# A change to a kernel

A Trainium2 kernel in raw Bass. Each change is traced through the code before it is run; then its result is given, and at the end why.

## The inputs

From the reference program:

~~~python
D_MODEL = 1024
BATCH = 1
SEQ = 512
DEPTH = 2
HEAD_DIM = 64
ROT_DIM = HEAD_DIM // 4
ROPE_THETA = 500000.0
A_HEADS = (D_MODEL // 2) // (2 * HEAD_DIM)
B_HEADS = (D_MODEL // 2) // HEAD_DIM
KV_LORA = D_MODEL // 4
IDX_HEADS = 4
IDX_DIM = 64
TOPK_MAX = 256
QBLOCK = 128
C_WIDTH = D_MODEL // 2
CONV_W = 3
POOL_WINDOWS = (2, 4, 8, 16)
POOL_WIDTH = D_MODEL // 2
POOL_GROUP = POOL_WIDTH // len(POOL_WINDOWS)
MEM_LEN = 256
X_HEADS = 4
X_HEAD_DIM = D_MODEL // 8
D_FF = 4 * D_MODEL
EPS = 1e-6
N_EVEN = (DEPTH + 1) // 2
N_ODD = DEPTH // 2
EVEN_SPLITS = (A_HEADS * 2 * HEAD_DIM, A_HEADS * 2 * HEAD_DIM, A_HEADS * 2 * HEAD_DIM,
               B_HEADS * HEAD_DIM, KV_LORA, IDX_HEADS * IDX_DIM, IDX_DIM, IDX_HEADS)
EVEN_IN = sum(EVEN_SPLITS)
ODD_SPLITS = (C_WIDTH, C_WIDTH, C_WIDTH, POOL_WIDTH)
ODD_IN = sum(ODD_SPLITS)
DEPTH_2 = 1
MIX_WIDTH = D_MODEL
MLSTM_WIDTH = MIX_WIDTH // 2
ATTN_WIDTH = MIX_WIDTH - MLSTM_WIDTH
MLSTM_HEADS = 4
MLSTM_QKV_BLOCK = 4
def setup_inputs(seed=0):
    out = dict(first_inputs(seed))
    for name, value in second_inputs(seed + 1).items():
        if name != "x":
            out[name + "_2"] = value
    return out
def setup_inputs(seed=0):
    import zlib
    import numpy as np
    out = dict(_drawn_inputs(seed))
    spreads = {}
    factors = {'g_xattn': 8.0,
     'g_mem': 5.953,
     'gq_x': 8.0,
     'gk_x': 8.0,
     'g_kv_b': 5.274,
     'gq_b': 8.0,
     'gk_b': 7.635,
     'g_kidx': 3.253,
     'pool_scale': 3.425,
     'b_ada_2': 6.75,
     'norm1_g_2': 8.0,
     'conv_b_2': 8.0,
     'b_igate_2': 171.256,
     'b_fgate_2': 3.873,
     'mlstm_norm_g_2': 64.0,
     'mlstm_skip_2': 8.0,
     'q_norm_g_2': 8.0,
     'k_norm_g_2': 8.0,
     'rel_bias_2': 8.0,
     'norm2_g_2': 8.0,
     'b_router_2': 22.88}
    for name, (base, spread) in spreads.items():
        noise = np.random.default_rng([zlib.crc32(name.encode()), seed]).standard_normal(out[name].shape)
        drawn = base * np.exp(spread * noise) if base else spread * noise
        out[name] = jnp.asarray(drawn.astype(out[name].dtype))
    for name, factor in factors.items():
        out[name] = (out[name] * factor).astype(out[name].dtype)
    return out
~~~

## The kernel

This version passes the check below. Parts that the changes do not touch are left out, as marked.

~~~python
from contextlib import ExitStack
import numpy as np
import concourse.bass as bass
from concourse import mybir
F32 = mybir.dt.float32
I32 = mybir.dt.int32
ACT = mybir.ActivationFunctionType
ALU = mybir.AluOpType
AX = mybir.AxisListType
P = 128
SEQ = 512
NT = SEQ // P
D = 1024
# ... lines 14 to 23 left out
FE = 2048
# ... lines 25 to 28 left out
    def up(self):
        self.g.totals[self.name] += 1
        return self.sem
    def at(self, n):
        return self.sem, self.base + n
# ... lines 34 to 51 left out
        self.psum = ctx.enter_context(nc.psum_tensor("banks", [P, 8, BANK], F32))
# ... lines 53 to 56 left out
    def counter(self, name):
        return Counter(self, name)
# ... lines 59 to 136 left out
def add_and_turn(g, act, gain, arrived):
# ... lines 138 to 144 left out
    added, turned, moved_v, moved_a = (g.counter(s) for s in ("x_added", "x_turned", "x_moved_v", "x_moved_a"))
    with ExitStack() as ctx:
# ... lines 147 to 152 left out
        def _(pe):
            def turn(t):
                pe.wait_ge(*added.at(NT + t + 1))
                if t >= 2:
                    pe.wait_ge(*moved_v.at(t - 1))
                    pe.wait_ge(*moved_a.at(t - 1))
                for k in range(KD):
                    mm = nc.tensor.transpose(g.psum[:, 2 * (t % 2) + k // 4, (k % 4) * P:(k % 4) * P + P],
                                             g.x[:, t, k * P:k * P + P], g.ident[:])
                mm.then_inc(turned.up(), 1)
# ... lines 163 to 177 left out
        def _(dve):
            def move(t):
                dve.wait_ge(*turned.at(t + 1))
                for half in range(2 if t == NT - 1 else 1):
                    ins = nc.vector.tensor_tensor(g.hT[:, 4 * half:4 * half + 4, t * P:t * P + P],
                                                  g.psum[:, 2 * (t % 2) + half, :].rearrange("p (k s) -> p k s", k=4),
                                                  gain[:, 4 * half:4 * half + 4].unsqueeze(2).to_broadcast([P, 4, P]),
                                                  ALU.mult)
                ins.then_inc(moved_v.up(), 1)
# ... lines 187 to 195 left out
        def _(act_eng):
# ... lines 197 to 200 left out
            def move(t):
                act_eng.wait_ge(*turned.at(t + 1))
                for k in range(4, KD):
                    ins = nc.scalar.activation(g.hT[:, k, t * P:t * P + P],
                                               g.psum[:, 2 * (t % 2) + 1, (k - 4) * P:(k - 4) * P + P], ACT.Copy,
                                               scale=gain[:, k:k + 1])
                ins.then_inc(moved_a.up(), 1)
# ... lines 208 to 227 left out
        self.summed, self.mixed, self.early_done, self.late_done, self.added = (g.counter("fold_" + n) for n in (
            "summed", "mixed", "early", "late", "added"))
# ... lines 230 to 241 left out
        bank = self.g.psum[:, self.BANK_OF[name], :]
# ... lines 243 to 303 left out
    def add(self, dve, p, names, scale=None):
# ... lines 305 to 325 left out
def fold_and_turn(g, act, gain, per, entry, scale=None, order=None):
    nc = g.nc
    turned, moved_v, moved_a = (g.counter(s) for s in ("x_turned", "x_moved_v", "x_moved_a"))
    at = g.taken
    with ExitStack() as ctx:
# ... lines 331 to 337 left out
        def _(pe):
            def turn(t, half, bank):
                pe.wait_ge(*fold.ready(t))
                for k in range(4):
                    mm = nc.tensor.transpose(g.psum[:, bank, k * P:k * P + P],
                                             g.x[:, t, (4 * half + k) * P:(4 * half + k + 1) * P], g.ident[:])
                mm.then_inc(turned.up(), 1)
            def unit(n):
                if n:
                    pe.wait_ge(*moved_a.at(n))
# ... lines 348 to 360 left out
            pe.wait_ge(*moved_a.at(4))
# ... lines 362 to 367 left out
        def _(dve):
            def move(t, bank):
                dve.wait_ge(*turned.at(2 * t + 1))
                nc.vector.tensor_tensor(g.hT[:, 0:4, t * P:t * P + P],
                                        g.psum[:, bank, :].rearrange("p (k s) -> p k s", k=4),
                                        gain[:, 0:4].unsqueeze(2).to_broadcast([P, 4, P]),
                                        ALU.mult).then_inc(moved_v.up(), 1)
# ... lines 375 to 394 left out
        def _(act_eng):
# ... lines 396 to 399 left out
            def move(t, half, bank):
                act_eng.wait_ge(*turned.at(2 * t + half + 1))
                for k in range(4):
                    ka = 4 * half + k
                    ins = nc.scalar.activation(g.hT[:, ka, t * P:t * P + P], g.psum[:, bank, k * P:k * P + P],
                                               ACT.Copy, scale=gain[:, ka:ka + 1])
                ins.then_inc(moved_a.up(), 1)
# ... lines 407 to 414 left out
def attend_steps(g, name, steps, probs, keyed, scale, lag, entry, rows=None, beside=None):
    nc = g.nc
    S, B = len(steps), 4
    ops = []
    for s, step in enumerate(steps):
        if step["opens"]:
            ops.append([])
        ops[-1].append(s)
# ... lines 423 to 425 left out
    s_scores, s_peak, s_probs, s_mixed, s_turned, s_out, s_read, s_copied_a, s_copied_v = (g.counter(n) for n in (
        "scores", "peak", "probs", "mixed", "turned", "out", "out_read", "moved_a", "moved_v"))
    s_joined, s_squared, s_scaled, s_rows_turned = (g.counter(n) for n in ("joined", "squared", "scaled", "x_turned"))
    s_rows_a, s_rows_v = g.counter("rows_moved_a"), g.counter("rows_moved_v")
    by_dve = [st["apart"] and s % 2 for s, st in enumerate(steps)]
    def wait_copied(eng, s, e):
        n = sum(by_dve[:s + 1])
        if e and by_dve[s]:
# ... lines 434 to 439 stand in the diff
        at = 0 if step["apart"] else (s - ops[op_of[s]][0]) * P
        return (keyed[op_of[s] % 2][:, e, 0:n, at:at + P],
                g.psum[:, 4 + e, 0:step["nk"]].rearrange("p (j q) -> p j q", q=P))
    with ExitStack() as ctx:
# ... lines 444 to 455 left out
        def _(pe):
            def scores(s):
# ... lines 458 to 464 left out
            def turn(s):
                step = steps[s]
                if step["apart"]:
                    pe.wait_ge(*s_probs.at(s + 1))
                else:
                    pe.wait_ge(*s_mixed.at(mixed_before[s]))
                for e in range(2):
                    if s:
                        wait_copied(pe, s - 1, e)
                    for j in range(step["nk"] // P):
                        mm = nc.tensor.transpose(g.psum[:, 4 + e, j * P:j * P + P], probs[:, s % B, e, j * P:j * P + P],
                                                 g.ident[:])
                    mm.then_inc(s_turned.up(), 1)
            def values(v):
                step = steps[ops[v][-1]]
                if beside and v == 1:
                    pe.wait_ge(*beside["moved"])
# ... lines 482 to 496 left out
                            mm = nc.tensor.matmul(g.psum[64 * e:64 * e + 64, 6 + v % 2, a:2 * P], step["v"][e][j],
                                                  held[:, e, j, a:2 * P], start=(j == 0), stop=(j == n - 1))
# ... lines 499 to 510 stand in the diff
                    pe.wait_ge(*s_peak.at(S))
                    pe.wait_ge(*s_scaled.at(NT))
                    for c in range(4):
                        for i in range(NT):
                            mm = nc.tensor.transpose(g.psum[:, c, i * P:i * P + P], rows["x"][:, i, c * P:c * P + P],
                                                     g.ident[:])
                        mm.then_inc(s_rows_turned.up(), 1)
        @block.vector
        def _(dve):
            v_ = nc.vector
            def peak(s):
                step = steps[s]
# ... lines 523 to 528 stand in the diff
                    ins = v_.tensor_tensor_reduce(probs[:, s % B, e, 0:step["nk"]],
                                                  g.psum[:, (s % 2) * 2 + e, 0:step["nk"]], step["bias"][e], -scale,
                                                  -NEG * 10, ALU.add, ALU.min, st[:, s % 8, 1, e:e + 1])
                ins.then_inc(s_peak.up(), 1)
            def mix(s):
# ... lines 534 to 541 left out
                ins.then_inc(s_mixed.up(), 1)
# ... lines 543 to 547 left out
            def finish(v):
                step = steps[ops[v][-1]]
                ps = g.psum[:, 6 + v % 2, :]
                if not step["apart"]:
                    dve.wait_ge(*s_out.at(v + 1))
                    v_.tensor_copy(step["out"], ps[:, 0:2 * P]).then_inc(s_read.up(), 1)
                    return
                r = st[:, v % 8, 3, :]
                dve.wait_ge(*s_probs.at(v + 1))
                g.vlink(v_.reciprocal(r, st[:, v % 8, 2, :]))
                g.vlink(v_.tensor_tensor(r, r, signs, ALU.mult))
                dve.wait_ge(*s_out.at(v + 1))
                g.vlink(v_.tensor_scalar(step["out"], ps[:, 0:P], r[:, 0:1], None, ALU.mult))
                v_.scalar_tensor_tensor(step["out"], ps[:, P:2 * P], r[:, 1:2], step["out"], ALU.mult,
                                        ALU.add).then_inc(s_read.up(), 1)
# ... lines 563 to 574 left out
            if rows:
                v_.memset(signs[:, 0:1], 1.0)
                v_.tensor_copy(signs[:, 1:2], g.neg_lam[:])
                g.vlink(v_.scalar_tensor_tensor(gains[:, 0:P], g.ident[:], rows["factor"], rows["gain"], ALU.mult,
                                                ALU.mult))
                v_.tensor_reduce(gain_col, gains[:, 0:P], AX.X, ALU.add).then_inc(s_joined.up(), 1)
# ... lines 581 to 588 stand in the diff
                    finish(last_of[s - lag - 2])
                if rows:
                    if s == apart + lag + 3:
# ... lines 592 to 598 left out
        def _(act):
# ... lines 600 to 607 left out
            def copy_turned(s, e):
# ... lines 609 to 611 left out
                if beside and s == ops[1][0] and e == 0:
                    act.wait_ge(*beside["free"])
                o, i = into(s, e)
                nc.scalar.activation(o, i, ACT.Copy).then_inc(s_copied_a.up(), 1)
            def square(v):
                act.wait_ge(*s_read.at(v + 1))
                if v:
                    act.wait_ge(*s_squared.at(v))
                h, i = divmod(v, NT)
                nc.scalar.activation(gains[:, 0:P], steps[v]["out"], ACT.Square,
# ... lines 622 to 636 stand in the diff
                for c in (0, 1):
                    act.wait_ge(*s_rows_turned.at(c + 1))
                    nc.scalar.activation(rows["out"][:, c, :], g.psum[:, c, :], ACT.Copy, scale=gain_col).then_inc(
                        s_rows_a.up(), 1)
        if beside:
            @block.gpsimd
            def _(pool):
                beside["pool"](pool)
COLS = dict(g_mix=0, g_xattn=16, g_mem=32, g_mlp=48, conv_w=64, pool_scale=76, conv_w_2=80, conv_b_2=100, norm1_g_2=104,
            norm2_g_2=112, mlstm_norm_g_2=120, mlstm_skip_2=124, q_norm_g_2=128, k_norm_g_2=129)
COL_SPLIT, COL_ROWS = 104, 130
ROW_GAINS = (("gq_a", 64), ("gk_a", 64), ("gq_b", 64), ("gk_b", 64), ("g_kidx", 64), ("g_sub_a", 128), ("g_kv_b", 256),
             ("gq_x", 256), ("gk_x", 256))
COL_VECTORS = tuple(COLS)
# ... lines 651 to 655 left out
    g.hT = g.sb("hT", [P, KD, SEQ])
    g.ident = g.sb("ident", [P, P])
    g.causal = g.sb("causal", [P, SEQ])
    g.zero = g.sb("zero", [P, 1])
    g.cols = g.sb("cols", [P, COL_ROWS])
# ... lines 661 to 663 left out
    g.row_stats = g.sb("row_stats", [P, 5, NT])
# ... lines 665 to 667 left out
    at = 0
# ... lines 669 to 673 left out
def opening(g, keys, kw, cq, spare):
# ... lines 675 to 685 left out
    made, zeroed, reduced, expo, dist_done, dist_added, cols_turned = (g.counter(n) for n in (
        "made", "zeroed", "reduced", "expo", "dist_done", "dist_added", "cols_turned"))
    turned, mem_squared, x_squared, krow_v, krow_a, key_squared, keyed = (g.counter(n) for n in (
        "turned", "mem_squared", "x_squared", "krow_v", "krow_a", "key_squared", "keyed"))
    scaled, x_scaled = g.counter("mem_scaled"), g.counter("x_scaled")
    free = {"v": g.counter("free_v"), "a": g.counter("free_a")}
    g.opening_free, g.row_stored, g.made = free, dist_written, made
# ... lines 693 to 703 left out
    moved = [u for u, un in enumerate(units) if un[0] not in ("kv", "in")]
# ... lines 705 to 709 left out
    with ExitStack() as ctx:
# ... lines 711 to 714 left out
        ang, turns, rest = (g.sb(n, [P, NT, 8], ctx=ctx) for n in ("angle", "turns", "rest"))
# ... lines 716 to 721 left out
        both = g.sb("key_gains", [P, 2, P], ctx=ctx)
# ... lines 723 to 728 left out
        def scale(kind, j):
# ... lines 730 to 821 left out
        def _(dve):
            v = nc.vector
            def evacuate(u):
                kind, i, j = units[u]
                wait_source(dve, u)
                src = source(u)
# ... lines 828 to 907 left out
        def _(act):
            def evacuate(u):
                kind, i, j = units[u]
                wait_source(act, u)
                src = source(u)
# ... lines 913 to 993 left out
    q_moved, squared, summed, sums_read, scored, peaked = (g.counter(n) for n in (
        "q_moved", "squared", "summed", "sums_read", "scored", "peaked"))
    exped, normed, turned, moved_v, moved_a, valued, y_moved = (g.counter(n) for n in (
        "exped", "normed", "turned", "moved_v", "moved_a", "valued", "y_moved"))
# ... lines 998 to 1038 left out
            def turn(h):
                if h:
                    pe.wait_ge(*moved_v.at(h))
                    pe.wait_ge(*moved_a.at(h))
                for i in range(NT):
                    pe.wait_ge(*normed.at(NT * h + i + 1))
                    for j in range(2):
                        mm = nc.tensor.transpose(g.psum[:, 4 + j, i * P:i * P + P],
                                                 probs[:, h % 2, i, j * P:j * P + P], g.ident[:])
                mm.then_inc(turned.up(), 1)
# ... lines 1049 to 1106 left out
            def move(h):
                dve.wait_ge(*turned.at(h + 1))
                if h >= 2:
                    dve.wait_ge(*valued.at(h - 1))
                nc.vector.tensor_copy(pT[:, h % 2, 0, :], g.psum[:, 4, :]).then_inc(moved_v.up(), 1)
# ... lines 1112 to 1146 left out
            def move(h):
                act.wait_ge(*turned.at(h + 1))
                if h >= 2:
                    act.wait_ge(*valued.at(h - 1))
                nc.scalar.activation(pT[:, h % 2, 1, :], g.psum[:, 5, :], ACT.Copy).then_inc(moved_a.up(), 1)
# ... lines 1152 to 1171 left out
def up_folded(g, u, t1, t2, t4, beside=None):
# ... lines 1173 to 1181 left out
    tokens, mixed, early_done, late_done, copied = (g.counter("fold_" + s) for s in (
        "summed", "mixed", "early", "late", "added"))
# ... lines 1184 to 1191 left out
    def part(b, r, a):
        return u[:, 4 * b + 2 * r:4 * b + 2 * r + 2, a * half:a * half + half]
# ... lines 1194 to 1344 left out
    return dict(pe=down_pe, dve=down_dve, built=built.at(6 * n))
# ... lines 1346 to 1356 left out
def index_select(g, dve, relued, read, wi, bias, scratch, small, topk=P):
# ... lines 1358 to 1382 left out
    tt, ts, stt = nc.vector.tensor_tensor, nc.vector.tensor_scalar, nc.vector.scalar_tensor_tensor
    step(lambda i: tt(isc[i], isc[i], g.causal[:, (NT - 1 - i) * P:SEQ], ALU.add))
    for r8 in range(topk // 8):
        src = work if r8 else isc
# ... lines 1387 to 1422 left out
    free = {e: g.counter("ei_free_" + e) for e in "va"}
# ... lines 1424 to 1429 left out
    turns = {"iT": [(ckT[:, k, :], [cq[:, i, k * P:k * P + P] for i in range(NT)]) for k in range(2)] +
                   [(qiT[:, k, :], [cq[:, i, 256 + k * P:256 + k * P + P] for i in range(NT)]) for k in range(2)] +
                   [(kiT[:], [ki2[:, i, :] for i in range(NT)])]}
# ... lines 1433 to 1482 left out
        def turn(name):
            for c, (out, _) in enumerate(turns[name]):
                if who[where[name, c]] == "v":
                    wait_done(dve, (name, c))
                    v.tensor_copy(out, g.psum[:, where[name, c] % 8, :]).then_inc(free["v"].up(), 1)
# ... lines 1488 to 1575 left out
        bias = g.sb("e_bias", [P, 1152], ctx=ctx)
# ... lines 1577 to 1619 left out
def odd_mixer(g):
# ... lines 1621 to 1630 left out
    tokens, mixed, early_done, late_done, copied = (g.counter("fold_" + s) for s in (
        "summed", "mixed", "early", "late", "added"))
    fold_v, fold_a, fold_squares = g.counter("x_moved_v").total(), g.counter("x_moved_a").total(), g.act_n
    opened, built, scaled, convolved, written, joined = (g.counter(s) for s in (
        "x_added", "x_turned", "x_moved_v", "probs", "freed_a", "joined"))
# ... lines 1636 to 1640 left out
    with ExitStack() as ctx:
        yT = g.sb("o_yT", [P, KD, SEQ], ctx=ctx)
        with ExitStack() as c2:
# ... lines 1644 to 1656 left out
            def part(b, r, a):
                return into[b][:, 2 * r:2 * r + 2, a * half:a * half + half]
# ... lines 1659 to 1856 left out
            def _(act):
# ... lines 1858 to 1867 left out
                for m in range(NT):
                    act.wait_ge(*mixed_pool.at(m + 1))
                    at = COLS["pool_scale"] + m
                    nc.scalar.activation(yT[:, 4 + m, :], g.psum[:, pool_banks[m], :], ACT.Copy,
                                         scale=g.cols[:, at:at + 1]).then_inc(written.up(), 1)
# ... lines 1873 to 1902 left out
def joined(inputs):
    def row(names):
        return np.concatenate([np.asarray(inputs[n], np.float32).reshape(-1) for n in names])
    cols = [np.asarray(inputs[n], np.float32).reshape(-1) for n in COL_VECTORS]
    cols = np.concatenate([np.tile(c, 2) if c.size < P else c for c in cols]).reshape(COL_ROWS, P)
    return {"col_vectors": cols,
            "row_vectors": row([n for n, _ in ROW_GAINS])[None], "lambda_vectors": row(LAMBDAS)[None]}
def modulation_parts(g, arena, mod):
# ... lines 1911 to 1913 left out
    silued, added = g.counter("c_silu"), g.counter("mod_added")
# ... lines 1915 to 1918 left out
    rows = t["w_ada_2"][0].rearrange("(k p) n -> p k n", p=P)
# ... lines 1920 to 1950 left out
def second_inputs(g, u, mod, aq, head_sums, square, diag, st, sums, turned_parts, entry):
# ... lines 1952 to 1959 left out
    columns, columns_read, columns_summed, gates, gates_v, gates_a = (g.counter(n) for n in (
# ... lines 1961 to 1963 left out
    squared, scaled, turned, moved_v, moved_a, aq_squared, aq_read, aq_moved = (g.counter(n) for n in (
        "squared", "scaled", "turned", "moved_v", "moved_a", "aq_squared", "aq_read", "aq_moved"))
    parts = (0, 1, 3, 4)
    rows = [(2, 0), (2, 1), (5, 0), (5, 1)]
# ... lines 1968 to 1976 left out
    def _(pe):
# ... lines 1978 to 1989 left out
        def turn(t, half, bank):
            pe.wait_ge(*scaled.at(t + 1))
            for k in range(4):
                ka = 4 * half + k
                mm = nc.tensor.matmul(g.psum[:, bank, k * P:k * P + P], g.x[:, t, ka * P:ka * P + P], diag[:, t, :],
                                      start=True, stop=True)
            mm.then_inc(turned.up(), 1)
# ... lines 1997 to 2037 left out
    def _(dve):
        v = nc.vector
        def norm(t):
# ... lines 2041 to 2044 left out
            for i in (t, t + 1):
                v.tensor_scalar(diag[:, i, :], g.ident[:], rstd[:, i:i + 1], None, ALU.mult).then_inc(scaled.up(), 1)
        def move(t, bank):
            dve.wait_ge(*turned.at(2 * t + 1))
            for k in range(4):
                ins = v.tensor_scalar(g.hT[:, k, t * P:t * P + P], g.psum[:, bank, k * P:k * P + P],
                                      g.modc[:, 1, k:k + 1], g.modc[:, 0, k:k + 1], ALU.mult, ALU.add)
            ins.then_inc(moved_v.up(), 1)
# ... lines 2053 to 2072 left out
        for i in (0, 2):
            dve.wait_ge(*gates.at(i + 1))
# ... lines 2075 to 2103 left out
    def _(act):
        for i in (1, 3):
            act.wait_ge(*gates.at(i + 1))
            nc.scalar.activation(row(i), g.psum[:, 3 + i, :], ACT.Copy).then_inc(gates_a.up(), 1)
        def squares(t):
# ... lines 2109 to 2111 left out
            nc.scalar.activation(square, g.x[:, t, :], ACT.Square, accum_out=total[:, t:t + 1]).then_inc(
                squared.up(), 1)
        def move(t, half, bank):
            act.wait_ge(*turned.at(2 * t + half + 1))
            for k in range(4):
                ka = 4 * half + k
                ins = nc.scalar.activation(g.hT[:, ka, t * P:t * P + P], g.psum[:, bank, k * P:k * P + P],
                                           ACT.Identity, bias=g.modc[:, 0, ka:ka + 1], scale=g.modc[:, 1, ka:ka + 1])
            ins.then_inc(moved_a.up(), 1)
# ... lines 2121 to 2131 left out
        for m in range(NT):
# ... lines 2133 to 2135 left out
            nc.scalar.activation(square[:, (m % 2) * BANK:(m % 2) * BANK + BANK], g.psum[:, 3 + m, :],
                                 ACT.Square).then_inc(aq_squared.up(), 1)
            nc.scalar.activation(aq[:, m, :], g.psum[:, 3 + m, :], ACT.Copy).then_inc(aq_moved.up(), 1)
    return aq_moved
def mixed_inputs(g, arena, part, oT, xcT, aq, ak, av, qkT, hr, head_sums, bias, bias_landed, aq_moved):
    nc, t = g.nc, g.t
    down_done = g.tiles - NT
    xmT, w1, vx = part(10240, 4, SEQ), part(12288, NT, SEQ), part(14336, NT, 4, P + 1)
# ... lines 2144 to 2155 stand in the diff
    qT, kT = qkT[:, 0:4, :], qkT[:, 4:8, :]
    w = [xmT, w1]
    scan = [(h, d) for h in range(4) for d in range(2)]
    N = len(scan)
    first = g.taken
    base = {}
    for name in ("xm", "o", "ak", "av"):
        base[name] = g.tiles
        g.tiles += NT
        g.done_at.append(g.tiles)
    g.taken = first + 4
    group = {n: first + i for i, n in enumerate(("xm", "o", "ak", "av"))}
    gates_landed, blocks_landed = g.sem("gates_landed"), g.sem("blocks_landed")
    zeroed, packed, gated, logf, lned, scanned, gates_turned, gates_moved, built = (g.counter(n) for n in (
        "zeroed", "packed", "gated", "logf", "lned", "scanned", "gates_turned", "gates_moved", "built"))
    xm_moved, summed, silued, made, q_moved, k_moved, v_moved, o_moved, skipped = (g.counter(n) for n in (
        "xm_moved", "summed", "silued", "made", "q_moved", "k_moved", "v_moved", "o_moved", "skipped"))
# ... lines 2173 to 2179 stand in the diff
        return g.psum[:, 5:7, :].rearrange("p b (t c) -> p b t c", t=2)[:, :, :, c0:c1]
    block = g.block
    @block.sync
    def _(sp):
# ... lines 2184 to 2188 left out
        with nc.allow_non_contiguous_dma(reason="four biases of four bytes each"):
            for i, (name, d) in enumerate((("b_igate_2", 0), ("b_igate_2", 1), ("b_fgate_2", 0), ("b_fgate_2", 1))):
                sp.dma_start(gate_bias[32 * i:32 * i + 4, :],
# ... lines 2192 to 2201 stand in the diff
        for i in range(3):
            for h in range(4):
                o = w_diag[:, i, h].rearrange("p (b j) -> p b j", j=4)
                src = w_blk[:, i, h].unsqueeze(1).to_broadcast([P, 32, 4])
                g.plink(nc.gpsimd.affine_select(out=o, in_=src, compare_op=ALU.is_ge, fill=0.0, base=0,
# ... lines 2207 to 2209 left out
        for s in range(4 * N):
# ... lines 2211 to 2217 left out
    def _(pe):
# ... lines 2219 to 2227 left out
        def blocks(h):
            for what in range(3):
# ... lines 2230 to 2242 left out
                mm.then_inc(made.up(), 1)
        def numerator(n):
            h, d = scan[n]
            pe.wait_ge(*s_mask.at(4 * n + 4))
            if n >= 1:
                pe.wait_ge(*s_fin.at(n))
            for tt in range(NT):
                js = range(0, tt + 1) if d == 0 else range(tt, NT)
                o = numbers(0, P + 1)[:, tt // 2, tt % 2, :]
                for j in js:
                    mm = nc.tensor.matmul(o, w[n % 2][:, j, tt * P:tt * P + P], vx[:, j, h, :], start=(j == js[0]),
                                          stop=(j == js[-1]))
            mm.then_inc(s_num.up(), 1)
# ... lines 2256 to 2264 left out
        mm.then_inc(gated.up(), 1)
# ... lines 2266 to 2283 left out
        pe.wait_ge(*o_moved.at(1))
        across("o", ws, 3, 5)
        for n, (h, d) in enumerate(scan):
# ... lines 2287 to 2308 left out
            else:
                pe.wait_ge(*o_moved.at(3))
# ... lines 2311 to 2314 left out
            if n == 1:
                pe.wait_ge(*o_moved.at(4))
            if n:
                numerator(n - 1)
        def turn(i):
            x, c = turns[i]
            if x is hr:
                pe.wait_ge(*h_scaled.at(c + 1))
            if i == 0:
                pe.wait_ge(*filled.at(N))
            elif i == 1:
# ... lines 2326 to 2341 stand in the diff
        q_gain, k_gain = (g.cols[:, COLS[n]:COLS[n] + 1] for n in ("q_norm_g_2", "k_norm_g_2"))
        v.tensor_tensor(gain, q_gain, k_gain, ALU.mult).then_inc(gain_made.up(), 1)
        g.vlink(v.memset(wp, 0.0))
# ... lines 2345 to 2350 left out
        for m in range(4):
            x, c = xmT[:, m, :], xcT[:, m, :]
            taps = [g.cols[:, COLS["conv_w_2"] + 4 * j + m:COLS["conv_w_2"] + 4 * j + m + 1] for j in range(5)]
# ... lines 2354 to 2361 left out
            ins.then_inc(summed.up(), 1)
        dve.wait_ge(*gated.at(1))
# ... lines 2364 to 2384 left out
        for h in range(4):
            u = 3 * h + 1
            dve.wait_ge(*made.at(u + 1))
# ... lines 2388 to 2390 left out
        at = g.psum[:, 4, 0:256].rearrange("p (t d x) -> p t d x", d=2, x=32)[:, :, :, 0:4]
# ... lines 2392 to 2402 left out
        def weigh(s):
# ... lines 2404 to 2408 left out
            if n >= 2:
                dve.wait_ge(*s_num.at(n - 1))
            v.tensor_tensor(w[n % 2][:, j, p:z], e[:, s % 2, p:z], g.psum[:, j, p:z], ALU.mult).then_inc(s_w.up(), 1)
        def finish(n):
            h, d = scan[n]
            dve.wait_ge(*s_num.at(n + 1))
            sums = numbers(P, P + 1)[:, :, :, 0]
            low, inv = (den[:, i, :].rearrange("p (b t) -> p b t", b=2) for i in range(2))
            en = enT[:, :, d, h].rearrange("p (b t) -> p b t", b=2)
            g.vlink(v.scalar_tensor_tensor(low, sums, -1.0, en, ALU.mult, ALU.max))
            g.vlink(v.tensor_tensor(low, sums, low, ALU.max))
            g.vlink(v.reciprocal(inv, low))
            if d == 0:
                o = hr[:, :, h * P:h * P + P].rearrange("p (b t) c -> p b t c", b=2)
                ins = v.tensor_tensor(o, numbers(0, P), inv.unsqueeze(3).to_broadcast([P, 2, 2, P]), ALU.mult)
            else:
                for tt in range(NT):
                    o = hr[:, tt, h * P:h * P + P]
                    ins = v.scalar_tensor_tensor(o, numbers(0, P)[:, tt // 2, tt % 2, :], den[:, 1, tt:tt + 1], o,
                                                 ALU.mult, ALU.add)
            ins.then_inc(s_fin.up(), 1)
            dve.wait_ge(*s_fin.at(n + 1))
        def head_scale(h):
            dve.wait_ge(*h_squared.at(h + 1))
            v.tensor_reduce(hst[:, 0, :], hr_square, AX.X, ALU.add).then_inc(h_read.up(), 1)
            dve.wait_ge(*h_read.at(h + 1))
            g.vlink(v.tensor_scalar(hst[:, 1, :], hst[:, 0, :], ROOT / P, ROOT * EPS, ALU.mult, ALU.add))
            rsqrt(g, hst[:, 2, :], hst[:, 1, :], hst[:, 3, :])
            o = hr[:, :, h * P:h * P + P]
            v.tensor_tensor(o, o, hst[:, 2, :].unsqueeze(2).to_broadcast([P, NT, P]), ALU.mult).then_inc(
                h_scaled.up(), 1)
        for s in range(4 * N + 1):
# ... lines 2441 to 2447 left out
            if s % 4 == 0 and s >= 8:
                finish(s // 4 - 2)
# ... lines 2450 to 2455 left out
                dve.wait_ge(*f_read.at(NT))
                scales()
            if s == 4 * 6 + 1:
# ... lines 2459 to 2466 stand in the diff
            act.wait_ge(g.tiles_done, base["xm"] + m + 1)
            nc.scalar.activation(xmT[:, m, :], g.psum[:, m, :], ACT.Copy).then_inc(xm_moved.up(), 1)
        def silu(m):
            act.wait_ge(*summed.at(m + 1))
            b = COLS["conv_b_2"] + m
            nc.scalar.activation(xcT[:, m, :], xcT[:, m, :], ACT.Silu, bias=g.cols[:, b:b + 1]).then_inc(
                silued.up(), 1)
        def take_blocks(h):
            u = 3 * h
            act.wait_ge(*made.at(u + 1))
            nc.scalar.activation(qT[:, h, :], g.psum[:, u % 4, :], ACT.Copy).then_inc(q_moved.up(), 1)
            act.wait_ge(*made.at(u + 3))
            nc.scalar.activation(vx[:, :, h, 0:P], g.psum[:, (u + 2) % 4, :].rearrange("p (t e) -> p t e", e=P),
                                 ACT.Copy).then_inc(v_moved.up(), 1)
        def take_o(m, bank):
            act.wait_ge(g.tiles_done, base["o"] + m + 1)
            nc.scalar.activation(oT[:, m, :], g.psum[:, bank, :], ACT.Sigmoid).then_inc(o_moved.up(), 1)
# ... lines 2484 to 2492 left out
        g.alink(nc.scalar.activation(eg, eg, ACT.Exp, scale=-1.0))
        nc.scalar.activation(eg, eg, ACT.Ln, bias=1.0).then_inc(lned.up(), 1)
# ... lines 2495 to 2506 left out
        act.wait_ge(*made.at(12))
        for m in range(4):
            c = COLS["mlstm_skip_2"] + m
            nc.scalar.activation(xcT[:, m, :], xcT[:, m, :], ACT.Copy, scale=g.cols[:, c:c + 1]).then_inc(
                skipped.up(), 1)
        act.wait_ge(*scanned.at(1))
        for n, (h, d) in enumerate(scan):
            for s in range(4 * n, 4 * n + 4):
                p, z = span(d, s % 4)
                act.wait_ge(*s_diff.at(s + 1))
                nc.scalar.activation(e[:, s % 2, p:z], e[:, s % 2, p:z], ACT.Exp, scale=-1.0).then_inc(s_exp.up(), 1)
            if n % 2 and n > 2:
                act.wait_ge(*s_fin.at(n - 1))
                if n > 3:
                    act.wait_ge(*h_read.at(n // 2 - 1))
                nc.scalar.activation(hr_square, hr[:, :, (n // 2 - 1) * P:(n // 2) * P], ACT.Square).then_inc(
# ... lines 2523 to 2525 left out
            if name == "ak":
                if m:
                    act.wait_ge(*f_read.at(m))
                nc.scalar.activation(ak_square, g.psum[:, 7, :], ACT.Square).then_inc(f_squared.up(), 1)
            elif m == 0:
                act.wait_ge(*f_read.at(NT))
            nc.scalar.activation((ak if name == "ak" else av)[:, m, :], g.psum[:, 7, :], ACT.Copy).then_inc(
                filled.up(), 1)
        def move(i):
            x, c = turns[i]
            act.wait_ge(*turned.at(i + 1))
            if x is aq:
                ins = nc.scalar.activation(qkT[:, c, :], g.psum[:, banks[i], :], ACT.Copy)
            elif x is ak:
                ins = nc.scalar.activation(qkT[:, 4 + c, :], g.psum[:, banks[i], :], ACT.Copy, scale=gain)
            else:
                n = COLS["mlstm_norm_g_2"] + c
# ... lines 2543 to 2581 stand in the diff
    first = g.taken
    base = g.tiles
    g.tiles += 2 * NT
# ... lines 2585 to 2589 left out
    x_turned, x_moved, logits_done, constant_done, weights_scaled, scaled, peaked, exponents, shares, shares_turned = (
        g.counter(n) for n in ("x_turned", "x_moved_a", "scored", "made", "weighted", "scaled",
                               "peak", "probs", "normed", "headed"))
    numbered, cut, cut_turned, marked, summed, ranked = (g.counter(n) for n in (
        "num", "exped", "rooted", "masked", "summed", "counted"))
# ... lines 2595 to 2599 left out
    at = [3 * D]
# ... lines 2601 to 2608 left out
    marks, ranks, before, total, logits = take(NT, 2, E), take(NT, 2, E), take(NT - 1, 2, E), take(E), take(NT, E)
    bias, sums, share = take(NT), take(NT), take(NT)
# ... lines 2611 to 2630 left out
    def tensor(pe):
# ... lines 2632 to 2650 left out
        def turn_shares(m):
            pe.wait_ge(*shares.at(m + 1))
            nc.tensor.transpose(g.psum[0:E, 7, m * P:m * P + P], aff[:, m, :], g.ident[:]).then_inc(
# ... lines 2654 to 2677 left out
        for u in range(2 * NT):
# ... lines 2679 to 2681 left out
            for k in range(KD):
                between(u, k)
                if u == 0 and k < HALF:
                    pe.wait_ge(*late["rows_gated"].at(k + 1))
# ... lines 2686 to 2731 left out
    def vector(dve):
        v = nc.vector
        def add_unit(u):
            m, b = u // 2, u % 2
            dve.wait_ge(g.tiles_done, base + u + 1)
            cols = slice(b * BANK, b * BANK + BANK)
# ... lines 2738 to 2823 left out
def experts(g, late, mod, gate2, out):
# ... lines 2825 to 2835 left out
    rows = out[0].rearrange("(t p) d -> p t d", p=P)
# ... lines 2837 to 2839 left out
    earlier = [(g0 + (s - g0) % RING) // RING for s in range(RING)] + [0] * RING
# ... lines 2841 to 2855 left out
        at = {}
# ... lines 2857 to 2888 left out
    xc, sg, y, h2, hot, gated, slot, aff, pos = (late[n] for n in ("xc", "sg", "y", "h2", "hot", "gated", "slot", "aff",
                                                                   "pos"))
    hT = mod[:, 0:FE].rearrange("p (f s) -> p f s", s=P)
# ... lines 2892 to 2927 left out
        for c, (at, n) in enumerate(cuts):
# ... lines 2929 to 2933 left out
    def _(pe):
# ... lines 2935 to 2944 left out
        def pair_of_groups(part, i, j, bank, lhs, start, stop, gathered=False):
# ... lines 2946 to 2982 left out
        def turn(i, b):
            pe.wait_ge(s_hid.sem, i * nf + (s_hid.base + b + 1))
            if b >= 2:
                pe.wait_ge(s_copy.sem, i * nf + (s_copy.base + b - 1))
            for c in range(4):
                mm = nc.tensor.transpose(g.psum[:, 4 + b % 2, c * P:c * P + P], hid[:, b % 2, c * P:c * P + P],
                                         g.ident[:])
            mm.then_inc(s_turn.up(), 1)
# ... lines 2991 to 3004 left out
        def scatter(i, u):
            if u >= 2:
                pe.wait_ge(s_add.sem, i * 2 * NT + (s_add.base + u - 1 - 2 * NT))
            tt, c = u // 2, u % 2
# ... lines 3009 to 3085 left out
    def _(act):
# ... lines 3087 to 3105 left out
        at, n = cuts[2]
        for tt in range(0, NT, 2):
            act.wait_ge(s_add.sem, (pairs - 1) * 2 * NT + (s_add.base + 2 * NT + tt + 1))
            act.dma_start(rows[:, tt, at:at + n], g.x[:, tt, at:at + n]).then_inc(written, 16)
    @block.vector
    def _(dve):
# ... lines 3112 to 3125 left out
        def add(i, u):
            tt, c = u // 2, u % 2
# ... lines 3128 to 3131 left out
        def last_add(c):
            at, n = cuts[c]
            for tt in range(NT):
                dve.wait_ge(s_back.sem, (pairs - 1) * 2 * NT + (s_back.base + c * NT + tt + 1))
                xs = g.x[:, tt, at:at + n]
                nc.vector.tensor_tensor(xs, g.psum[:, last_banks[c][tt], 0:n], xs, ALU.add).then_inc(
# ... lines 3138 to 3190 left out
def second_block(g, out):
# ... lines 3192 to 3196 left out
    with ExitStack() as ctx:
        arena = g.sb("second_arena", [P, ARENA], ctx=ctx)[:]
        def part(at, *shape):
            n = int(np.prod(shape))
            names = " ".join("abcd"[:len(shape)])
            return arena[:, at:at + n].rearrange(f"p ({names}) -> p {names}", **dict(zip("abcd", shape)))
# ... lines 3203 to 3205 left out
        aq = part(18100, NT, BANK)
        head_sums = g.sb("s_head_stats", [P, 4, 32], ctx=ctx)
        aq_moved = second_inputs(g, u, mod, aq, head_sums, part(16384, D), part(17408, NT, P), part(17920, 4, NT),
                                 part(18100, 2, 4, 2, P), part(17936, 160), entry)
        av, qkT, ak, hr = part(0, NT, BANK), part(2048, KD, SEQ), part(6144, NT, BANK), part(8192, NT, BANK)
        oT, xcT = (mod[:, a * D:(a + 2) * D].rearrange("p (h s) -> p h s", h=4) for a in (0, 3))
        bias = part(10240, 8, 896)
        bias_landed = [g.sem(f"distance_bias_landed_{i}") for i in range(3)]
# ... lines 3214 to 3220 stand in the diff
                      v=[[av[:, j, (2 * p + e) * 64:(2 * p + e) * 64 + 64] for j in range(NT)] for e in range(2)],
# ... lines 3222 to 3230 stand in the diff
        stats = head_sums.rearrange("p a b -> p (a b)")
        late = dict(two_slots=arena[:, 0:8192], slots=[arena[:, i * 4096:(i + 1) * 4096] for i in range(3)] + [flat(g.hT)], h2=part(12288, NT, D),
                    xT=part(16384, 12, P), y=arena[:, 16384:16384 + D], xc=part(17408, KD, P),
                    slot=arena[:, 18432:18432 + CAP], hot=part(18496, NT, P), gated=part(19008, NT, P),
                    sg=arena[:, 19520:19520 + SEQ], aff=stats[:, 0:NT * EXPERTS].rearrange("p (t e) -> p t e", t=NT),
                    pos=stats[:, NT * EXPERTS:2 * NT * EXPERTS].rearrange("p (t e) -> p t e", t=NT),
                    rows_gated=memory_rows["gated"], read=g.counter("out_read").total(), out=g.counter("out").total())
# ... lines 3238 to 3254 left out
def halves(w):
    l, rows, cols = w.shape
    w = w.reshape(l, 2, rows // (4 * P), 2, P, cols)
    return np.ascontiguousarray(w.transpose(0, 2, 4, 1, 3, 5)).reshape(l, rows // (4 * P), P, 4 * cols)
def packed(w, narrow=False):
    _, e, rows, cols = w.shape
# ... lines 3261 to 3291 left out
~~~

## The check

Each version is built for the chip and then run in the instruction-level simulator with its race detector on. The run must end, and the outputs must be finite and agree with the reference within bounds. A version can fail by a data race, a semaphore race, a deadlock, NaN or inf, wrong values, a read of memory that it has not written, or a refusal by the build. The simulator fills memory that was never written with NaN and refuses most reads of bytes that still belong to an earlier tile.

## Change 1, to the kernel above

~~~diff
--- before.py
+++ after.py
@@ -434,6 +434,8 @@
             eng.wait_ge(*s_copied_v.at(n))
         else:
             eng.wait_ge(*s_copied_a.at(2 * s + e + 1 - sum(by_dve[:s])))
+    if beside:
+        beside["follow"](s_mixed)
     def into(s, e):
         step = steps[s]
         n = step["nk"] // P
@@ -499,12 +501,16 @@
                 mm.then_inc(s_out.up(), 1)
             entry(pe)
             for s in range(S + lag + 1):
+                if beside and s == 1:
+                    beside["free_banks"](pe)
                 if s < S:
                     scores(s)
-                if beside and s == 1:
-                    beside["pe"](pe)
+                if beside and s < 2:
+                    beside["pe"][s](pe)
                 if 0 <= s - lag < S:
                     turn(s - lag)
+                if beside and s == 2:
+                    beside["pe"][s](pe)
                 if s - lag - 1 in last_of:
                     values(last_of[s - lag - 1])
                 if rows and s == S:
@@ -523,6 +529,8 @@
                 dve.wait_ge(*s_scores.at(s + 1))
                 if s >= B:
                     dve.wait_ge(*s_turned.at(2 * (s - B) + 2))
+                if beside and s == 2:
+                    dve.wait_ge(*beside["turned"])
                 for e in range(2):
                     if "ready" in step:
                         dve.wait_ge(*step["ready"][e])
@@ -581,8 +589,12 @@
             for s in range(S + lag + 2):
                 if s < S:
                     peak(s)
+                if beside and s == 0:
+                    beside["dve"][0]()
                 if 1 <= s <= S:
                     mix(s - 1)
+                if beside and s == 1:
+                    beside["dve"][1]()
                 if 0 <= s - lag < S and by_dve[s - lag]:
                     copy_turned(s - lag)
                 if s - lag - 2 in last_of:
@@ -622,15 +634,17 @@
                                      accum_out=total[:, 4 * i + h:4 * i + h + 1]).then_inc(s_squared.up(), 1)
             if rows:
                 act.wait_ge(*s_joined.at(1))
-            if beside:
-                beside["act"](act)
             for s in range(S + lag):
                 if s >= lag:
                     copy_turned(s - lag, 0)
                     if not by_dve[s - lag]:
                         copy_turned(s - lag, 1)
+                if beside and s == 2:
+                    beside["act"][2](act)
                 if s < S:
                     exponent(s)
+                if beside and s < 2:
+                    beside["act"][s](act)
                 if rows and 0 <= s - lag - 3 < apart:
                     square(s - lag - 3)
             if rows:
@@ -2144,12 +2158,12 @@
     e = part(16400, 2, SEQ)
     mrow = arena[0:64, 17424:17424 + SEQ]
     aT, enT = part(17936, NT, 2, 4), part(17968, NT, 2, 4)
-    den, hst = part(18000, 2, NT), part(18008, 4, NT)
+    den, hst = part(18000, 2, NT), g.row_stats
     w_diag, w_blk = part(12288, 3, 4, P), part(13824, 3, 4, 4)
     wp, gw, pre, gate_bias = part(6144, KD, P), part(7168, KD, 16), part(7296, SEQ), part(7808, 1)
     gain = part(18030, 1)
-    turns = [(x, c) for c in range(4) for x in (aq, ak)] + [(hr, c) for c in range(3)]
-    banks = [7, 4, 0, 1, 2, 3, 7, 4, 0, 1, 2]
+    turns = [(x, c) for c in range(4) for x in (aq, ak)] + [(hr, c) for c in range(4)]
+    banks = [7, 4, 0, 1, 2, 3, 7, 4, 7, 6, 7, 7]
     f, eg, cum, a = (arena[0:64, i * SEQ:i * SEQ + SEQ] for i in range(4))
     nm = arena[0:64, 8192:8192 + SEQ]
     ak_square, hr_square = part(0, SEQ), g.causal[:].rearrange("p (t d) -> p t d", t=NT)
@@ -2173,7 +2187,8 @@
     s_s, s_m, s_diff, s_exp, s_w, s_mask, s_num, s_fin, filled, f_squared, f_read, h_squared, h_read = (
         g.counter(n) for n in ("scores", "mrow", "diff", "exp", "weighted", "masked", "num", "finished", "filled",
                                        "f_squared", "f_read", "h_squared", "h_read"))
-    turned, moved, gain_made, h_scaled = (g.counter(n) for n in ("turned", "moved_a", "gain_made", "joined"))
+    turned, moved, gain_made, h_scaled = (g.counter(n) for n in ("cols_turned", "cols_moved", "gain_made", "rows_scaled"))
+    then = {}
     def span(d, j):
         return (j * P, SEQ) if d == 0 else (0, (j + 1) * P)
     def numbers(c0, c1):
@@ -2192,10 +2207,11 @@
                              t[name][0, d].rearrange("(h o) -> h o", o=1)).then_inc(gates_landed, 16)
         g.prefetch(sp, g.taken)
         sp.wait_ge(g.copied, 16)
-        sp.wait_ge(*s_num.at(N))
         for h in range(8):
+            if h in (0, 2):
+                sp.wait_ge(*s_num.at(N - 1 if h == 0 else N))
             src = bass.AP(g.distances.tensor, g.distances[h].offset + 127, [[1023, P], [1, 896]])
-            sp.dma_start(bias[:, h, :], src).then_inc(bias_landed[min((h + 2) // 3, 2)], 16)
+            sp.dma_start(bias[:, h, :], src).then_inc(bias_landed[min(h // 2, 2)], 16)
     @block.gpsimd
     def _(pool):
         pool.wait_ge(blocks_landed, 48)
@@ -2326,16 +2342,23 @@
                 pe.wait_ge(*s_diff.at(4 * N))
             elif i < 6:
                 pe.wait_ge(*s_w.at(4 * N - 5 + i))
+            elif banks[i] == 6:
+                pe.wait_ge(*s_fin.at(N))
             else:
-                pe.wait_ge(*moved.at(i - 5))
+                pe.wait_ge(*moved.at(max(j for j in range(i) if banks[j] == banks[i]) + 1))
             for tt in range(NT):
                 mm = nc.tensor.transpose(g.psum[:, banks[i], tt * P:tt * P + P], x[:, tt, c * P:c * P + P], g.ident[:])
             mm.then_inc(turned.up(), 1)
-        for i in range(3):
+        for i in range(8):
             turn(i)
-        numerator(N - 1)
-        for i in range(3, len(turns)):
-            turn(i)
+        def last_numerator(pe):
+            numerator(N - 1)
+        def three_rows(pe):
+            for i in range(8, 11):
+                turn(i)
+        def last_row(pe):
+            turn(11)
+        then["pe"] = (last_numerator, three_rows, last_row)
     @block.vector
     def _(dve):
         v = nc.vector
@@ -2459,8 +2482,7 @@
                 scale_rows(ak)
             if s % 8 == 7 and s > 8:
                 head_scale(s // 8 - 1)
-        finish(N - 1)
-        head_scale(3)
+        then["dve"] = (lambda: finish(N - 1), lambda: head_scale(3))
     @block.scalar
     def _(act):
         def take_xm(m):
@@ -2543,39 +2565,36 @@
                 ins = nc.scalar.activation(g.hT[:, c, :], g.psum[:, banks[i], :], ACT.Copy, scale=g.cols[:, n:n + 1])
             ins.then_inc(moved.up(), 1)
         act.wait_ge(*gain_made.at(1))
-        for i in range(5):
+        for i in range(8):
             move(i)
-        act.wait_ge(*s_fin.at(N))
-        act.wait_ge(*h_read.at(3))
-        nc.scalar.activation(hr_square, hr[:, :, 3 * P:4 * P], ACT.Square).then_inc(h_squared.up(), 1)
-        for i in range(5, len(turns)):
-            move(i)
-    return dict(turns=moved.at(len(turns)), skipped=skipped.at(4), gates=o_moved.at(4), scaled=h_scaled.at(4),
-                finished=s_fin.at(N))
-def last_head(g, hr, xcT, oT, before):
+        def two_rows(act):
+            move(8)
+            act.wait_ge(*s_fin.at(N))
+            act.wait_ge(*h_read.at(3))
+            nc.scalar.activation(hr_square, hr[:, :, 3 * P:4 * P], ACT.Square).then_inc(h_squared.up(), 1)
+            move(9)
+        then["act"] = (two_rows, lambda act: move(10), lambda act: move(11))
+    return dict(then, rows=[moved.at(9 + h) for h in range(4)], scores=(moved.at(4), moved.at(6)),
+                skipped=skipped.at(4), gates=o_moved.at(4), turned=turned.at(len(turns)), moved=moved.at(len(turns)))
+def gated_heads(g, xcT, oT, before):
     nc = g.nc
-    turned, moved, added, gated = (g.counter(n) for n in ("made", "skipped", "summed", "rows_gated"))
-    def on_tensor(pe):
-        pe.wait_ge(*before["scaled"])
-        for tt in range(NT):
-            mm = nc.tensor.transpose(g.psum[:, 7, tt * P:tt * P + P], hr[:, tt, 3 * P:4 * P], g.ident[:])
-        mm.then_inc(turned.up(), 1)
-    def on_scalar(act):
-        c = COLS["mlstm_norm_g_2"] + 3
-        act.wait_ge(*turned.at(1))
-        nc.scalar.activation(g.hT[:, 3, :], g.psum[:, 7, :], ACT.Copy, scale=g.cols[:, c:c + 1]).then_inc(moved.up(), 1)
+    added, gated = (g.counter(n) for n in ("summed", "rows_gated"))
+    mixed = []
+    def follow(counter):
+        mixed.append(counter)
     def on_pool(pool):
-        pool.wait_ge(*before["turns"])
         pool.wait_ge(*before["skipped"])
         pool.wait_ge(*before["gates"])
+        pool.wait_ge(*mixed[0].at(1))
         for h in range(4):
-            if h == 3:
-                pool.wait_ge(*moved.at(1))
+            pool.wait_ge(*before["rows"][h])
             nc.gpsimd.tensor_tensor(g.hT[:, h, :], g.hT[:, h, :], xcT[:, h, :], ALU.add).then_inc(added.up(), 1)
         for h in range(4):
             pool.wait_ge(*added.at(h + 1))
+            pool.wait_ge(*mixed[0].at(6 + h))
             nc.gpsimd.tensor_tensor(g.hT[:, h, :], g.hT[:, h, :], oT[:, h, :], ALU.mult).then_inc(gated.up(), 1)
-    return dict(pe=on_tensor, act=on_scalar, pool=on_pool, moved=moved.at(1), free=added.at(4), gated=gated)
+    return dict(before, follow=follow, free_banks=lambda pe: pe.wait_ge(*before["scores"][1]), pool=on_pool,
+                free=added.at(4), gated=gated)
 def close_parts(g, late, mod):
     nc, t = g.nc, g.t
     E, HALF = EXPERTS, KD // 2
@@ -3214,7 +3233,7 @@
         moved = mixed_inputs(g, arena, part, oT, xcT, aq, ak, av, qkT, hr, head_sums, bias, bias_landed, aq_moved)
         QT, KT = qkT[:, 0:4, :], qkT[:, 4:8, :]
         def landed(h):
-            return bias_landed[min((h + 2) // 3, 2)], (16, 48, 64)[min((h + 2) // 3, 2)]
+            return bias_landed[min(h // 2, 2)], (32, 32, 64)[min(h // 2, 2)]
         steps = [dict(apart=False, opens=i % 2 == 0, nk=SEQ, q=[QT[64 * e:64 * e + 64, p, i * P:i * P + P] for e in range(2)],
                       k=[KT[64 * e:64 * e + 64, p, :] for e in range(2)],
                       bias=[bias[:, 2 * p + e, 384 - P * i:896 - P * i] for e in range(2)],
@@ -3222,9 +3241,8 @@
                       out=g.hT[:, 4 + p, (i - 1) * P:(i + 1) * P], ready=[landed(2 * p + e) for e in range(2)],
                       **{"from": [0] * NT}) for p in range(4) for i in range(NT)]
         def turns_moved(pe):
-            pe.wait_ge(*moved["turns"])
-            pe.wait_ge(*moved["finished"])
-        memory_rows = last_head(g, hr, xcT, oT, moved)
+            pe.wait_ge(*moved["scores"][0])
+        memory_rows = gated_heads(g, xcT, oT, moved)
         attend_steps(g, "s_att", steps, part(6144, 4, 2, BANK),
                      [a.rearrange("p (e j q) -> p e j q", e=2, j=4) for a in
                       (part(17920, 2048), mod[:, 3 * D:5 * D])], 0.125, 2, turns_moved, beside=memory_rows)
~~~

### Trace

1. The diff, hunk by hunk.
- `attend_steps`: `beside["follow"](s_mixed)` is called at build time.
- PE loop: `free_banks` before `scores(1)`; `beside["pe"][0]` and `[1]` after `scores(0)` and `scores(1)`; `[2]` after `turn` at s == 2.
- `peak(2)` on DVE waits for `beside["turned"]`. DVE pieces: `finish(N-1)` after `peak(0)`, `head_scale(3)` after `mix(0)`.
- ACT: `[0]`, `[1]` after `exponent(0)`, `exponent(1)`; `[2]` before `exponent(2)`.
- `mixed_inputs`: `hst` moves to `g.row_stats`; `turns` has 12 entries, `banks` = [7,4,0,1,2,3,7,4,7,6,7,7]; counters are renamed `cols_turned`, `cols_moved`, `rows_scaled`.
- Bias DMAs: h 0,1 after `s_num.at(7)`, the rest after `s_num.at(8)`; semaphores are grouped 2/2/4.
- `last_head` becomes `gated_heads`; the entry wait is `scores[0]` = `moved.at(4)`.

2. Bias semaphores. `min(h // 2, 2)` gives h 0,1 → 0, h 2,3 → 1, h 4..7 → 2. Totals are 32, 32, 64, and `landed` returns (32, 32, 64). Each wait is for the full total, so no partial count is used.

3. Bias space. `bias = part(10240, 8, 896)` spans 10240..17408. h 0,1 cover 10240..12032 and h 2 starts at 12032. `xmT` is 10240..12288, `w1` 12288..14336, `vx` 14336..16400, and `e` starts at 16400. With N = 8, `w = [xmT, w1]`, so n = 6 uses `xmT` and n = 7 uses `w1`. `s_num.at(7)` means numerator(6) is done, the last reader of `xmT`. Heads 0,1 stay inside 10240..12032, inside `xmT`. The DVE writes of `w[0]` precede numerator(6). Heads 2..7 wait for `s_num.at(8)`, which covers `w1` and `vx`. h 7 spans 16512..17408, inside `e` (16400..17424). `e` is read by `weigh`, which numerator(7) follows through `s_mask.at(4n+4)`. It closes.

4. A circular wait on heads 2..7? numerator(7) runs on PE after `scores(0)`, and `peak(0)` on DVE needs `landed(0)` and `landed(1)`, both on semaphore 0, needing only `s_num.at(7)`. Step 4 (p = 1) needs heads 2,3, long after numerator(7). No cycle here.

5. Banks for the PE tail. turn(0) uses bank 7 after `filled.at(N)`, turn(1) bank 4 after `s_diff.at(32)`. Turns 2..5 use banks 0..3 after `s_w.at(4*N-5+i)` = 29..32. turn(6), bank 7: max j = 0, so `moved.at(1)`. turn(7), bank 4: `moved.at(2)`. turn(8), bank 7: j = 6, `moved.at(7)`. turn(9), bank 6: `s_fin.at(N)`. turn(10), bank 7: j = 8, `moved.at(9)`. turn(11), bank 7: j = 10, `moved.at(11)`. All match `move(i)` incrementing in order on ACT.

6. `scores(0)` writes banks 0 and 1, `scores(1)` banks 2 and 3 (from `g.psum[:, (s % 2) * 2 + e, ...]`). Banks 0 and 1 hold turns 2 and 3, freed by `moved.at(4)` = `scores[0]`; banks 2 and 3 hold turns 4 and 5, freed by `moved.at(6)` = `scores[1]`, waited in `free_banks`. `scores(0)` needs Q and K pair 0, turns 0 and 1, covered by 4. Pair 1 is first used at s = 4 and needs moved 3,4, and later pairs need up to 8: turn(8) waits for `moved.at(7)`, and turn(10)'s `moved.at(9)` precedes `scores(4)`. Covered.

7. numerator(7) writes banks 5 and 6 (`g.psum[:, 5:7, :]`) after `s_mask.at(32)` and `s_fin.at(7)`. Does anything else use banks 5,6 then? `turn(0)` of attention at s = 2 (lag 2) writes banks 4 and 5; `values` at s - lag - 1 uses banks 6 and 7. Attention's turn(0) runs on PE at s = 2 and waits `s_mixed.at(mixed_before[0])`. Bank 5 is read by `finish(7)`, on DVE after `peak(0)` and before `mix(0)`. Any `s_mixed` increment follows `finish(7)` in DVE issue order; its own `dve.wait_ge(*s_fin.at(n + 1))` at its end makes it complete first. Bank 4 was read by `move(7)`, the 8th increment; PE's turn(10) waited `moved.at(9)`. Closed.

8. PE at s = 2: `scores(2)`, then attention `turn(0)`, then `last_row` = turn(11) in bank 7. `values(0)` uses bank 6 + 0 = 6 when `last_of` holds step 1, at s = 4. Bank 6 was read by `move(9)`; PE waited `moved.at(11)` in turn(11). `values(1)` at bank 7 begins no earlier than s = 6, and `beside["moved"]` = `moved.at(12)` is waited at `v == 1`. Good.

9. Order cycles. PE: scores(0), numerator(7), scores(1), turns 8..10, scores(2), turn(0), turn(11). DVE: peak(0), finish(7), mix(0) after peak(1), head_scale(3), `peak(2)` waiting `turned.at(12)`. The loop at s = 1 runs `peak(1)`, `mix(0)`, `head_scale(3)`. ACT: moves 0..7, exponent(0), move(8), square after `s_fin.at(8)`, move(9), exponent(1), move(10), copy_turned(0, ·), move(11), exponent(2). mix(0) needs exponent(0); exponent(0) needs peak(0). head_scale(3) needs `h_squared.at(4)`, issued in `two_rows` after `s_fin.at(8)`, no cycle. turn(9) needs `s_fin.at(8)`, from finish(7) needing numerator(7), which is ahead of it on PE.

10. Does `peak(2)` deadlock? It waits on turn(11), which is PE's last piece at s = 2. Before it PE runs `scores(2)`, attention `turn(0)`. `turn(0)` has `apart=False`, so it waits `s_mixed.at(mixed_before[0])`. The `mixed_before` definition is left out; each `mix` reads probs of a step pair or a single step. The added pool waits `mixed[0].at(6 + h)` fit any count of at least 9. Since `mix(0)` is issued before `peak(2)`, a requirement of `mix(0)` only is met. `mix(1)` is issued at s = 2 after `peak(2)`; if `turn(0)` needed it, a cycle would arise.

11. `mixed_before[0]` must order turn of step 0, whose probs are `probs[:, s % B]`, so one step's mix suffices. `lag` = 2 and the DVE loop issues `mix(s - 1)` singly, with one increment per call. Nothing printed makes step 0's turn need step 1. turn(11) then needs `h_scaled.at(4)` (head_scale(3) precedes) and `moved.at(11)`: move(10) is after exponent(1), which needs peak(1), issued before `mix(0)`. Then ACT's `copy_turned(0,0)` waits for attention `turn(0)`, ahead of turn(11) on PE. move(11) waits turn(11). No cycle.

12. Why does `peak(2)` wait for `turned`? Attention's `probs = part(6144, 4, 2, BANK)` spans 6144..10240 and `hr = part(8192, NT, BANK)` spans 8192..10240. Slots are 1024 wide: slot 0 6144..7168, slot 1 7168..8192, slot 2 8192..9216. Slots 2,3 overlap `hr`; slots 0,1 overlap `ak` (6144..8192). `ak` is read by odd turns up to i = 7. `peak(0)` writes slot 0 after `s_scores.at(1)`, and `scores(0)` follows turn(7) on PE; the Trainium skill states MATMULs start and complete in program order, and a scores increment on a later matmul covers them. `hr` readers: finish (DVE), head_scale (DVE), ACT Square, turns 8..11, all before `turned.at(12)`. Slot 3 is written by peak(3), later.

13. Score destinations versus `finish(7)`: `den` at 18000, `enT` at 17968, `gain` at 18030. `keyed[0]` = `part(17920, 2048)` spans 17920..19968 and overlaps `den`, `enT` and `gain`. It is written by ACT's `copy_turned(0, 0)` after attention turn(0), itself after `s_mixed`, after `finish(7)`. `gain` is read by moves 1,3,5,7, earlier on ACT; with the write reached through PE's `moved` waits, ordered. `aq` at 18100..20148 is read by even turns up to 6, before that. `hst` would have overlapped too, and it now is `g.row_stats`, shape [P, 5, NT]. `hst[:, 0..3, :]` fits.

14. Is `row_stats` free, or does `attend_steps` use it as `st`? `st[:, s % 8, 1, e:e + 1]` needs four axes, so it is another tensor. Earlier `g.row_stats` uses are not printed; the aq/ak row scales in `mixed_inputs` are on the same DVE, where same-engine reads need semaphores, and the last `scale_rows(ak)` precedes. `head_sums` is passed for that purpose.

15. `hr_square` is `g.causal`: the ACT Square waits `h_read.at(3)`. `keyed[1]` = `mod[:, 3*D:5*D]` is `xcT`. It is written for op 1 at s == ops[1][0] with `beside["free"]` = `added.at(4)`. Steps with `opens=i % 2 == 0`: ops[1][0] = 2, ACT copies it at s = 4. Pool: adds 0..3 need `rows[h]` = `moved.at(9 + h)`; the last is `moved.at(12)`, ACT before exponent(2). Then the muls wait `mixed.at(6..9)`, after the adds. ACT at s = 4 waits only for the adds. No cycle.

16. The `mixed[0].at(6 + h)` wait needs mix count 9 of S = 16 steps. Does anything waiting on `gated` hold those mixes? `rows_gated` is consumed by `close_parts`, afterwards. Counter bases: `s_mixed` is named "mixed", and `follow` is called before its `up` calls; `at` uses `self.base + n`, fixed at creation, so it is valid at build time.

17. Counter names. `moved` is "cols_moved", `turned` "cols_turned", `h_scaled` "rows_scaled". Attention's counters "scores", "peak", "probs", "mixed", "turned", "moved_a" now overlap in time with the leftover pieces, and the renaming avoids sharing. The still-live ones are `s_num` "num", `s_fin` "finished", `h_squared`, `h_read`, `s_mask` "masked". `s_s` is named "scores", the same as attention's `s_scores`, but all its ups are on PE before. Attention's "scores" base counts totals at creation, after `s_s` has been fully counted. "summed" is created by `gated_heads`: its last earlier ups are on DVE in `mixed_inputs`, four of them, consumed by `silu`. Pool's new ups follow `skipped.at(4)`, which follows the silus. "rows_gated" is fresh.

18. Race of build order: the `total` of `s_num`, `s_fin` must include leftover ups; other counters created between are of other names. `moved.at(12)` uses base plus n, so it does not rely on the total. `turned` was renamed since attention's "turned" would have been based before the leftovers. "probs" and "rooted" are not involved. `rsqrt` and `g.vlink` inside `head_scale(3)` use the DVE link counter, traced in issue order from the attention block's DVE function. The pieces are closures over `nc` and `v`; `numerator` uses its block's `pe`, the same engine object, as `dve` in `finish` is. If the outer `pe` handle named a closed block, waits would depend on it; both are handles of `g.block`'s engines, whose body is not printed.

19. A Python scoping check: `two_rows(act)` shadows `act`; `move(8)` uses the outer `act.wait_ge`. `then` is filled inside the decorated functions, and `dict(then, ...)` is built at return. This requires `g.block` to run the function at decoration. The existing `built`/`totals` bookkeeping (`g.counter("out").total()`) relies on immediate tracing as well, and `up()` must run before `total()` reads it.

20. Does the pool's write of `g.hT[:, h]` collide with attention output `g.hT[:, 4 + p]`? No. `move(8+c)` writes `g.hT[:, c]`, waited by `rows[h]`. `oT` is `mod[:, 0:2D]`, untouched by `keyed[1]`.

21. Banks 7 and `filled`: move(6) reads bank 7 before turn(8). ACT's order has move(8) after exponent(0), needing peak(0), needing bias 0,1 and scores(0). PE's turn(10) waits move(8). Nothing earlier on PE waits on move(8). `exponent(1)` writing probs slot 1 is on `ak`, done.

22. Weighing. The riskiest new access is `peak(2)` writing over `hr` while rows 0..3 are still being transposed; `dve.wait_ge(*beside["turned"])` at 12 closes it. Next is the early bias DMA into `xmT`, closed by `s_num.at(N - 1)`. The remaining doubt lies in unseen lines: `mixed_before`, other users of `g.row_stats`, and the engine handles. No printed line yields a failure, so the forecast is a pass.

Verdict before the run: it passes the check (chance of passing: 77 in 100).

### Result

The version passed the check. It also gave the right result on a Trainium2 chip.

## Why change 1 passed

A near version failed with a data race:

~~~text
PsumBankConflict: PSUM bank conflict (core 0): PE WRITE(banks) and the earlier Activation READ(banks) both use PSUM bank 4, partitions 0-31, and nothing orders them: the earlier instruction is Activation instruction #727 and engine PE is only synchronized with Activation instructions through #721.
Prior Instruction I-10794 : ACT Activation wait:S[turned]>=105 out=[dt.float32@second_arena_set+17920:[[20148, 128], [256, 4], [1, 128]]] in=[dt.float32@banks_set+2048:[[4096, 128], [1, 512]], 0, 1, 0] func=ActivationFunctionType.Copy  update:S[moved_a]++1
[cut]
~~~

From that version to this one:

~~~diff
--- before.py
+++ after.py
@@ -2188,5 +2188,5 @@
         g.counter(n) for n in ("scores", "mrow", "diff", "exp", "weighted", "masked", "num", "finished", "filled",
                                        "f_squared", "f_read", "h_squared", "h_read"))
-    turned, moved, gain_made, h_scaled = (g.counter(n) for n in ("turned", "moved_a", "gain_made", "joined"))
+    turned, moved, gain_made, h_scaled = (g.counter(n) for n in ("cols_turned", "cols_moved", "gain_made", "rows_scaled"))
     then = {}
     def span(d, j):
~~~

One place where this change can break is the semaphore sharing between the deferred pieces and attention. Moves 8 to 11 and turns 8 to 11 of `mixed_inputs` are now emitted inside `attend_steps`, after its counters exist. `at` returns `self.base + n`, and `up` counts by name. If both use `"moved_a"`, ACT's deferred moves raise the semaphore that attention counts from its base.

ACT order is move(8), move(9), exponent(1), move(10), then `copy_turned(0, 0)`. With a shared name that copy is the fourth increment past the base, yet PE waits for it with `s_copied_a.at(2 * s + e + 1 - sum(by_dve[:s]))`, that is `at(1)`, which move(8) already meets. PE may then overwrite bank 4 under the copy.

The near version's message shows the same sharing on `turned`: the copy's wait, `s_turned.at(1)`, is already met by the deferred turn(8). An ACT Copy reads `banks_set+2048` (bank 4), writes `second_arena_set+17920` (`keyed[0]`), waits on `S[turned]` and updates `S[moved_a]`. The PE write is ordered only through #721, the read is #727. The message does not identify the PE instruction; it is likely attention's `turn(0)`, whose output the copy should read. The only differing line renames these counters to `"cols_turned"`, `"cols_moved"` and `"rows_scaled"`. The rule comes from the code's counters; the message confirms its effect.

The trace in hindsight. The forecast was right. Steps 17 and 18 decided it: renaming "avoids sharing", since attention's counter "would have been based before the leftovers". The near version's run confirms that risk. Step 22 ranked `peak(2)` over `hr` and the early bias DMA higher; removing those waits is not run.



Steps 10 and 11 rested on the unprinted `mixed_before`, step 14 on unprinted uses of `g.row_stats`, and steps 18 and 19 on how the block functions are traced and what the engine handles are. The pass shows no deadlock, race or build failure from these in the simulator, and the chip run gave the right result.

To carry over. When instructions are deferred into a later routine whose counters take their base at creation, check that the deferred increments use no semaphore name that the routine counts; otherwise its waits are met early.
